# Schedule tables for transposing the second token half of x: turns on the tensor engine, T1 on the vector engine, B22 copies on the scalar engine

A Trainium2 kernel in raw Bass, reviewed for correctness before it was run.

## The reference

~~~python
import math
import jax, jax.numpy as jnp
from jax import lax
import numpy as np
D_MODEL = 2048
BATCH = 1
SEQ = 1024
DEPTH = 1
CHUNK = 64
HEAD_DIM = 64
N_HEADS = 16
N_KV_HEADS = 2
GROUP = N_HEADS // N_KV_HEADS
ATTN_WIDTH = N_HEADS * HEAD_DIM
KV_WIDTH = N_KV_HEADS * HEAD_DIM
WINDOW = 128
WINDOW_CHUNKS = WINDOW // CHUNK
BAND = WINDOW_CHUNKS * CHUNK
N_BUCKETS = 32
MAX_DISTANCE = 128
CONV_WIDTH = D_MODEL // 2
CONV_K = 3
D_MIX = ATTN_WIDTH + CONV_WIDTH
SPLIT_SIZES = (ATTN_WIDTH, KV_WIDTH, KV_WIDTH, ATTN_WIDTH,
               CONV_WIDTH, CONV_WIDTH, CONV_WIDTH, CONV_WIDTH)
SPLIT_POINTS = tuple(int(s) for s in np.cumsum(SPLIT_SIZES)[:-1])
IN_COLS = int(sum(SPLIT_SIZES))
EPS = 1e-6
NEG = -1e30
kernel_name = "hymba_swa_sink_shortconv_t5bias"
def rmsnorm(x, w):
    xf = x.astype(jnp.float32)
    y = xf * lax.rsqrt(jnp.mean(xf * xf, axis=-1, keepdims=True) + EPS)
    return (y * w.astype(jnp.float32)).astype(x.dtype)
def t5_bucket(rel):
    n = -rel
    half = N_BUCKETS // 2
    ret = (n < 0).astype(np.int32) * half
    n = np.abs(n)
    max_exact = half // 2
    nf = np.maximum(n, 1).astype(np.float32)
    large = max_exact + (np.log(nf / max_exact) / math.log(MAX_DISTANCE / max_exact)
                         * (half - max_exact)).astype(np.int32)
    large = np.minimum(large, half - 1)
    return ret + np.where(n < max_exact, n, large).astype(np.int32)
def band_bias(rel_bias):
    i = np.arange(CHUNK)[:, None]
    j = np.arange(BAND)[None, :]
    rel = j - (WINDOW_CHUNKS - 1) * CHUNK - i
    bucket = jnp.asarray(t5_bucket(rel))
    b = jnp.take(rel_bias.astype(jnp.float32), bucket, axis=0)
    return jnp.transpose(b, (2, 0, 1)).reshape(N_KV_HEADS, GROUP, CHUNK, BAND)
def make_band(t):
    parts = []
    for s in reversed(range(WINDOW_CHUNKS)):
        if s == 0:
            parts.append(t)
        else:
            pad = [(0, 0)] * t.ndim
            pad[1] = (s, 0)
            parts.append(jnp.pad(t, pad)[:, :-s])
    return jnp.concatenate(parts, axis=2)
def swa_sink_attention(q, k, v, sinks, rel_bias):
    b_, s_, _ = q.shape
    nc = s_ // CHUNK
    q = q.reshape(b_, nc, CHUNK, N_KV_HEADS, GROUP, HEAD_DIM)
    kb = make_band(k.reshape(b_, nc, CHUNK, N_KV_HEADS, HEAD_DIM))
    vb = make_band(v.reshape(b_, nc, CHUNK, N_KV_HEADS, HEAD_DIM))
    logits = jnp.einsum('bnqkgd,bnskd->bnkgqs', q, kb).astype(jnp.float32)
    logits = logits * (1.0 / math.sqrt(HEAD_DIM)) + band_bias(rel_bias)[None, None]
    key_back = (WINDOW_CHUNKS - 1) - jnp.arange(BAND) // CHUNK
    valid = jnp.arange(nc)[:, None] >= key_back[None, :]
    logits = jnp.where(valid[None, :, None, None, None, :], logits, NEG)
    sink = sinks.astype(jnp.float32).reshape(1, 1, N_KV_HEADS, GROUP, 1, 1)
    m = jnp.maximum(jnp.max(logits, axis=-1, keepdims=True), sink)
    p = jnp.exp(logits - m)
    denom = jnp.sum(p, axis=-1, keepdims=True) + jnp.exp(sink - m)
    p = (p / denom).astype(vb.dtype)
    o = jnp.einsum('bnkgqs,bnskd->bnqkgd', p, vb)
    return o.reshape(b_, s_, ATTN_WIDTH)
def short_gated_conv(h, c_gate, b_gate, conv_w, conv_b):
    u = c_gate * h
    up = jnp.pad(u, ((0, 0), (CONV_K - 1, 0), (0, 0)))
    s_ = u.shape[1]
    y = conv_b
    for t in range(CONV_K):
        y = y + conv_w[t] * up[:, t:t + s_]
    return b_gate * y
def setup_inputs(seed: int = 0) -> dict:
    key = jax.random.key(seed)
    ks = jax.random.split(key, 9)
    f32 = jnp.float32
    x = jax.random.normal(ks[0], (BATCH, SEQ, D_MODEL), f32)
    norm_w = 1.0 + 0.02 * jax.random.normal(ks[1], (DEPTH, D_MODEL), f32)
    w_in = jax.random.normal(ks[2], (DEPTH, D_MODEL, IN_COLS), f32) * D_MODEL ** -0.5
    sinks = jax.random.normal(ks[3], (DEPTH, N_HEADS), f32)
    conv_w = jax.random.normal(ks[4], (DEPTH, CONV_K, CONV_WIDTH), f32) * CONV_K ** -0.5
    conv_b = 0.01 * jax.random.normal(ks[5], (DEPTH, CONV_WIDTH), f32)
    w_out = jax.random.normal(ks[6], (DEPTH, D_MIX, D_MODEL), f32) * D_MIX ** -0.5
    rel_bias = 0.5 * jax.random.normal(ks[7], (N_BUCKETS, N_HEADS), f32)
    final_norm_w = 1.0 + 0.02 * jax.random.normal(ks[8], (D_MODEL,), f32)
    return {"x": x, "norm_w": norm_w, "w_in": w_in, "sinks": sinks,
            "conv_w": conv_w, "conv_b": conv_b, "w_out": w_out,
            "rel_bias": rel_bias, "final_norm_w": final_norm_w}
def reference(x, norm_w, w_in, sinks, conv_w, conv_b, w_out, rel_bias, final_norm_w):
    for l in range(DEPTH):
        hn = rmsnorm(x, norm_w[l])
        proj = jnp.einsum('bsd,de->bse', hn, w_in[l])
        q, k, v, g_attn, h, c_gate, b_gate, g_conv = jnp.split(proj, SPLIT_POINTS, axis=-1)
        attn = swa_sink_attention(q, k, v, sinks[l], rel_bias)
        conv = short_gated_conv(h, c_gate, b_gate, conv_w[l], conv_b[l])
        mixed = jnp.concatenate([attn * jax.nn.silu(g_attn),
                                 conv * jax.nn.silu(g_conv)], axis=-1)
        x = x + jnp.einsum('bse,ed->bsd', mixed, w_out[l])
    return rmsnorm(x, final_norm_w)
_drawn_inputs = setup_inputs
def setup_inputs(seed=0):
    import zlib
    import numpy as np
    out = dict(_drawn_inputs(seed))
    spreads = {}
    factors = {'norm_w': 3.449, 'sinks': 64.0, 'conv_b': 61.587, 'final_norm_w': 8.186, 'rel_bias': 5.706}
    for name, (base, spread) in spreads.items():
        noise = np.random.default_rng([zlib.crc32(name.encode()), seed]).standard_normal(out[name].shape)
        drawn = base * np.exp(spread * noise) if base else spread * noise
        out[name] = __import__('jax').numpy.asarray(drawn.astype(out[name].dtype))
    for name, factor in factors.items():
        out[name] = (out[name] * factor).astype(out[name].dtype)
    return out
~~~

## The kernel before

This version deadlocked:

~~~text
DeadlockException: Deadlock detected!
simulate(): machine quiescent with 41 timeline(s) still parked — deadlock:
  core 0 I-124: parked on SemWait { wait: SyncWait { sync_type: semaphore, id: 135, ant_name: Some("x1_turned"), wait_mode: sem_ge_imm, wait_value: Some(16), wait_reg: None }, receive_overhead_ns: 0 }
  core 0 I-1653: parked on SemWait { wait: SyncWait { sync_type: semaphore, id: 168, ant_name: Some("x_lo_ready"), wait_mode: sem_ge_imm, wait_value: Some(17), wait_reg: None }, receive_overhead_ns: 8 }
  core 0 I-2044: parked on SemWait { wait: SyncWait { sync_type: semaphore, id: 136, ant_name: Some("x1_placed"), wait_mode: sem_ge_imm, wait_value: Some(1), wait_reg: None }, receive_overhead_ns: 4 }
  core 0 I-4065: parked on SemWait { wait: SyncWait { sync_type: semaphore, id: 167, ant_name: Some("x_hi_ready"), wait_mode: sem_ge_imm, wait_value: Some(17), wait_reg: None }, receive_overhead_ns: 7 }
  core 0 I-4067: parked on DeviceAcquire { device: Engine { engine: DVE, component: WAIT_STAGE }, role: OTHER, parts: DeviceParts { mask: 65535, mode: 0 } }
  core 0 I-6991: parked on DeviceAcquire { device: Engine { engine: PE, component: WAIT_STAGE }, role: OTHER, parts: DeviceParts { mask: 65535, mode: 0 } }
  core 0 I-6991: parked on SemWait { wait: SyncWait { sync_type: semaphore, id: 136, ant_name: Some("x1_placed"), wait_mode: sem_ge_imm, wait_value: Some(1), wait_reg: None }, receive_overhead_ns: 29 }
[cut]
~~~

Parts that the change does not touch are left out, as marked.

~~~python
import math
from contextlib import ExitStack
import numpy as np
import concourse.bass as bass
from concourse import mybir
F32 = mybir.dt.float32
F32R = mybir.dt.float32r
ALU = mybir.AluOpType
ACT = mybir.ActivationFunctionType
AX_X = mybir.AxisListType.X
P = 128
D = 2048
S = 1024
CHUNK = 64
HEAD = 64
BAND = 2 * CHUNK
HEADS = 16
KVH = 2
PAIRS = HEADS // KVH // 2
ATTN = HEADS * HEAD
CONV = 1024
TAPS = 3
BUCKETS = 32
MAX_DISTANCE = 128
EPS = 1e-6
NEG = -1e30
SCALE = 1.0 / math.sqrt(HEAD)
REL = 192
LB = BAND + 1
N = 512
ST = S // P
KT = D // P
HK = KT // 2
QP = HK // 2
UNITS = S // CHUNK * KVH
GROUPS = CONV // P
K_ROW = ATTN
V_ROW = ATTN + KVH * HEAD
QKV_TILES = V_ROW // P + 1
GATE_COL = QKV_TILES * P
CONV_COL = GATE_COL + ATTN
GATES, QKV, CONV0, OUT0, OUT1 = 0, 1, 2, 6, 7
BLOCKS = 8
ORDER = [(2, 1, 3, 6, 7, 5, 4)] + [(2, 1, 6, 7, 5, 3, 4)] * 5 + [(1, 2, 3, 6, 7, 5, 4), (2, 1, 6, 7, 5, 3, 4)]
AT = [{p: i for i, p in enumerate(o)} for o in ORDER]
ON_CHIP = (GATES, OUT0)
W_HOME = {1: (0, 0), 2: (0, 1), 3: (0, 1), 6: (0, 0), 7: (0, 0), 5: (1, 0), 4: (1, 1)}
X_HOME = {1: (0, 0), 2: (0, 1), 3: (1, 1), 6: (1, 1), 7: (0, 0), 5: (1, 0), 4: (1, 1)}
WIDE = (4, 5, 4, 4, 4, 4, 4, 4)
LEN = 7 * QP
STEPS = BLOCKS * LEN
NW = 3
XH = 5
TAIL = 3
HALVES = (slice(0, N // 2), slice(N // 2, N))
COPIED = [(o[0], 3, 7) if b in ON_CHIP else (o[0], 6, 7) for b, o in enumerate(ORDER)]
ADDED = [(o[1], 6, 5, 4) if b in ON_CHIP else (o[1], 5, 3, 4) for b, o in enumerate(ORDER)]
QKV_KEYS = (True, False, True, False)
QKV_PARTS = (2, 3, 5, 6)
QKV_STORES = (4, 7, 11, 14)
UNIT0 = CONV0 * LEN + 5
UNIT = 12
OUT0_S12_AT = (0, 1, 4, 5)
CONV_TAPS0_AT = ((2, 1, 1), (2, 1, 3), (2, 2, 1))
CONV_MIX1_AT = ((6, 1, 3), (6, 2, 1), (6, 2, 3))
CONV_MIX0_AT = ((0, 0, 3), (0, 1, 0))
def at(b, p, q=0):
    return b * LEN + AT[b][p] * QP + q
def place(n):
    return n // LEN, ORDER[n // LEN][n % LEN // QP], n % QP
def copy_count(b, p, t):
    return sum(3 * w for w in WIDE[:b]) + COPIED[b].index(p) * WIDE[b] + t + 1
def sum_count(b, p, t):
    return sum(4 * w for w in WIDE[:b]) + ADDED[b].index(p) * WIDE[b] + t + 1
def tiles_done(b, p, t):
    return sum(7 * (w - 1) for w in WIDE[:b]) + AT[b][p] * (WIDE[b] - 1) + t + 1
BANK, BANK_BEFORE = {}, {}
def _banks():
    held, free, loose = {}, [0, 1, 2, 3, 4, 5], []
    for b in range(BLOCKS):
        if b == CONV0:
            free = [k for k in free + loose if k != 5]
            loose = []
        elif b == OUT0:
            free = free + loose + [5, 6, 7]
            loose = []
        for p in ORDER[b]:
            if (b, p) == (GATES, 3):
                free = free + [6, 7]
            if (b, p) == (QKV, 2):
                free = [k for k in free + loose if k < 6]
                loose = []
            goes_on = {6: 1, 7: 6}.get(p)
            if p == 3 and b not in ON_CHIP:
                goes_on = 5
            mine = []
            for t in range(WIDE[b]):
                if goes_on:
                    k = BANK[b, goes_on, t]
                else:
                    if t > 0 and loose:
                        free.append(loose.pop(0))
                    if not free:
                        free.append(loose.pop(0))
                    k = free.pop(0)
                BANK[b, p, t] = k
                BANK_BEFORE[b, p, t] = held.get(k)
                held[k] = (b, p, t)
                mine.append(k)
            free += loose
            loose = []
            if not (p in (1, 6) or (p == 5 and b not in ON_CHIP)):
                loose = mine
_banks()
LAST_BANKS = (BANK[OUT1, 4, 3], BANK[OUT1, 3, 0])
def is_parted(n):
    return n < QP
X_PLACE, X_BEFORE, X_TURN, S_TURN = {}, {}, {}, {}
def x_pair(n):
    return (n + 2) % 4
def _slots():
    holder, loads, stores = {}, {}, {}
    for n in range(STEPS):
        b = n // LEN
        if b in ON_CHIP:
            if n % LEN == 0:
                stores = {}
            for i in range(2):
                l = 2 * (n % LEN) + i
                k = (l + 4) % XH
                X_BEFORE[n, i] = [holder[k]] if k in holder else []
                holder[k] = (n, i)
                if not is_parted(n):
                    stores[k] = stores.get(k, 0) + 1
                S_TURN[n, i] = (k, 16 * stores.get(k, 0))
        else:
            k = x_pair(n)
            places = ((0, 1), (2, 3), (5,), (6,))[k]
            X_BEFORE[n, 0] = [holder[j] for j in places if j in holder]
            for j in places:
                holder[j] = (n, 0)
            loads[k] = loads.get(k, 0) + 1
            X_TURN[n] = 16 * loads[k]
_slots()
BANK0 = (4, 5, 6, 7, 6, 7, 6, 3)
FACTOR_BANK = 7
BANK1 = (2, 3, 6, 7)
TILES1 = (7, 4, 5, 6)
WARM = 10
TURN0_AT = {(2, 3): (0,), (3, 0): (1,), (3, 2): (2,), (4, 0): (3,), (4, 1): (4,), (4, 2): (5,), (4, 3): (6,), (5, 0): (7,)}
PLACE0_AT = {(3, 2): (0, 1), (3, 3): (2,), (4, 1): (3, 4), (4, 3): (5,), (5, 0): (6,), (5, 1): (7,)}
SQUARE_HI_AT = {(0, 1): 0, (0, 3): 1, (1, 0): 2, (1, 1): 3}
SQUARE_LO_AT = {(1, 2): (0,), (2, 0): (1,), (2, 1): (2,)}
SQUARED_BY_DVE = (2, 1)
ADD_SQUARES_AT = {(1, 0): (0,), (1, 3): (1, 2, 3)}
SUM_AT = (3, 0)
VAR0_AT = (2, 2)
FACTORS_AT = (3, 1)
SQUARE_AT = {(3, 0): 7, (3, 3): 4, (4, 1): 5, (4, 2): 6}
VAR_AT = {(3, 1): 7, (4, 0): 4, (4, 2): 5, (4, 3): 6}
SCALE_LO_AT = {(4, 2): 7, (4, 3): 4, (5, 0): 5}
SCALE_FIRST_AT = {(5, 1): 6}
SCALE_HI_AT = {(6, 0): (7, 4, 5, 6)}
TURN1_AT = {(6, 1): (0, 1, 2, 3), (6, 3): (4, 5, 6, 7), (7, 1): (8, 9), (7, 2): (10, 11, 12), (7, 3): (13, 14, 15)}
T1_AT = {(6, 1): (0, 1, 2, 3), (7, 0): (4, 5, 6, 7)}
PLACE1_AT = {(7, 1): (8,), (7, 2): (9, 10, 11), (7, 3): (12, 13), (8, 0): (14, 15)}
OUT_P2_AT = {(4, 0): (0, 1), (4, 1): (2, 3)}
W_HI_AT = {(0, 2): 2, (2, 0): 3, (2, 3): 4, (3, 0): 5, (4, 0): 6, (5, 2): 7, (6, 1): 8, (7, 2): 9}
W_LO_AT = {(0, 2): 2, (2, 0): 3, (2, 3): 4, (3, 1): 5, (4, 1): 6, (5, 3): 7, (7, 0): 8, (7, 3): 9}
W_TABLED = 10
S1_AT = {(5, 0): 0, (7, 0): 1, (7, 2): 2, (8, 0): 3}
S24_AT = {(6, 1): 0, (7, 1): 1, (7, 3): 2, (8, 2): 3}
X_HI_AT = {(0, 2): (4, 5), (1, 1): (6, 7), (3, 2): (8, 9), (4, 0): (10,),
           (4, 1): (11,), (4, 3): (12,), (5, 0): (13,), (5, 1): (14,), (5, 3): (15,), (7, 1): (16,), (7, 2): (17,),
           (7, 3): (18,)}
X_LO_AT = {(0, 2): (4, 5), (1, 1): (6, 7), (3, 2): (8, 9), (4, 0): (10,),
           (4, 2): (11,), (4, 3): (12,), (5, 0): (13,), (5, 1): (14,), (5, 3): (15,), (7, 1): (16,), (7, 2): (17,),
           (7, 3): (18,)}
X_TABLED = 19
B21_AT = {(10, 3): 0, (13, 3): 1, (18, 3): 2, (19, 3): 3}
PARK_AT = {(11, 1): 0, (11, 3): 1, (15, 1): 2, (16, 1): 3, (21, 1): 4, (21, 3): 5, (22, 1): 6, (22, 3): 7}
STAGED = 4
def t5_one_hot():
    rel = np.arange(REL) - (BAND - 1)
    n = -rel
    half = BUCKETS // 2
    ret = (n < 0).astype(np.int32) * half
    n = np.abs(n)
    max_exact = half // 2
    nf = np.maximum(n, 1).astype(np.float32)
    large = max_exact + (np.log(nf / max_exact) / math.log(MAX_DISTANCE / max_exact)
                         * (half - max_exact)).astype(np.int32)
    large = np.minimum(large, half - 1)
    bucket = ret + np.where(n < max_exact, n, large).astype(np.int32)
    return (bucket[None, :] == np.arange(BUCKETS)[:, None]).astype(np.float32)
def build(nc, x, x_t, col_params, sinks, rel_bias, final_norm_w, one_hot, w_blocks, w_more, out):
    ctx = ExitStack()
    with ctx:
        def sem(name):
            return ctx.enter_context(nc.semaphore(name))
        def sb(name, shape, offset, dt=F32):
            return nc.alloc_sbuf_tensor_at(name, shape, dt, offset=16512 + offset)[(slice(None),) * len(shape)]
        qkv_park = nc.dram_tensor("qkv_park", [2, QKV_TILES * P, CHUNK + S], F32, kind="Internal").ap()
        gate_park = nc.dram_tensor("gate_park", [ATTN, S], F32, kind="Internal").ap()
        mix_park = nc.dram_tensor("mix_park", [ATTN + CONV, S], F32, kind="Internal").ap()
        rel_park = nc.dram_tensor("rel_park", [HEADS, CHUNK, REL], F32, kind="Internal").ap()
        x_park = nc.dram_tensor("x_park", [2, LEN, P, 2, 2 * N], F32, kind="Internal").ap()
        y_park = nc.dram_tensor("y_park", [S, 2 * N], F32, kind="Internal").ap()
        KB = 1024
        raw = sb("raw", [P, 2, KT, N], 0)
        e = sb("e", [P, 4, 4, N], 64 * KB)
        Z = 96 * KB
        z = sb("z", [P, 2, KT, N], Z)
        w_ring = sb("w_ring", [P, NW, 2, 2, N], 160 * KB, F32R)
        X = 184 * KB
        x_main = sb("x_main", [P, XH, 2, N], X, F32R)
        x_far = [sb(f"x_far{i}", [P, 2, 2, N], Z + (48 + 8 * i) * KB, F32R) for i in range(2)]
        M = 204 * KB
        ident = sb("ident", [P, P], M)
        cols = sb("cols", [P, (TAPS + 1) * GROUPS + KT], M + 512)
        small = sb("small", [P, 128], M + 704)
        ssq = sb("ssq", [P, ST, 4], M + 1216)
        scratch = sb("scratch", [P, N], M + 1344)
        factor_row = scratch
        x_low = z[:, 1, HK:, :].rearrange("p (t a) c -> p t (a c)", t=4)
        x_tile = {4 + i: [e[:, 1 + i, 2 * c:2 * c + 2, :].rearrange("p t c -> p (t c)") for c in range(2)]
                  for i in range(3)}
        x_tile[7] = [place[:, 1, k:k + 2, :].rearrange("p a c -> p (a c)") for place, k in ((z, 4), (raw, 14))]
        square = z[:, 1, 0:2, :].rearrange("p a c -> p (a c)")
        square_by_dve = raw[:, 1, 10:12, :].rearrange("p a c -> p (a c)")
        squares = [z[:, 1, 2:4, :], raw[:, 1, 12:14, :], e[:, 0, 0:2, :], e[:, 0, 2:4, :]]
        park_stage = [e[:, i, 2 * j:2 * j + 2, :] for i in (1, 3) for j in range(2)]
        taps = cols[:, 0:(TAPS + 1) * GROUPS].rearrange("p (t g) -> p t g", t=TAPS + 1)
        norm_col = cols[:, (TAPS + 1) * GROUPS:]
        x_raw = sb("x_raw", [P, 2, KT, P], Z)
        e_more = sb("e_more", [P, 4, N], Z + 16 * KB)
        stage = sb("stage", [P, 4, N], Z + 24 * KB)
        xw = sb("xw", [P, 2, 2, HK, P], Z + 32 * KB, F32R)
        stage_more = sb("stage_more", [P, N], X + 16 * KB)
        rel_rows = sb("rel_rows", [BUCKETS, HEADS], X + 18 * KB)
        hot_rows = sb("hot_rows", [BUCKETS, REL], X + 18 * KB + 64)
        rel_tab = sb("rel_tab", [HEADS, REL], X + 18 * KB + 832)
        zeros = sb("zeros", [P, CHUNK], X + 18 * KB + 1600)
        bias = sb("bias", [P, HEADS // 2, BAND], Z)
        logits = [sb(f"logits{i}", [P, PAIRS, LB], Z + 4096 + 2080 * i) for i in range(KVH)]
        probs = sb("probs", [P, PAIRS, LB], Z + 8256)
        v_win = sb("v_win", [P, BAND], Z + 10336)
        g_cur = sb("g_cur", [P, PAIRS, CHUNK], Z + 11360)
        o_mix = sb("o_mix", [P, PAIRS, CHUNK], Z + 12384)
        o_lo = sb("o_lo", [P, PAIRS, CHUNK], Z + 13408)
        q_cur = sb("q_cur", [P, PAIRS * 2, CHUNK], Z + 14432, F32R)
        k_cur = sb("k_cur", [P, 2, BAND], Z + 16480, F32R)
        pt_hi = sb("pt_hi", [P, N], Z + 17504, F32R)
        pt_lo = sb("pt_lo", [P, N], Z + 19552, F32R)
        v_cur = sb("v_cur", [P, KVH, 2, HEAD], Z + 21600, F32R)
        u_buf = sb("u_buf", [P, 2, 2 + S], Z + 32 * KB - 32)
        y_buf = sb("y_buf", [P, 2, S], Z + 40 * KB)
        resid = [z[:, 0, 4 * i:4 * i + 4, :] for i in (0, 2, 3, 1)]
        y_back = [raw[:, 1, 0:HK, :].rearrange("p (t a) c -> p t (a c)", t=4),
                  z[:, 1, 0:HK, :].rearrange("p (t a) c -> p t (a c)", t=4)]
        final_row = raw[:, 0, 0:4, :].rearrange("p a c -> p (a c)")
        square_dump = raw[:, 0, 4:6, :].rearrange("p a c -> p (a c)")
        x_ssq = small[:, 0:8]
        x_var = small[:, 8:16]
        x_rstd = small[:, 16:24]
        minus_half = small[:, 24:28]
        x_ssq_lo = small[:, 80:88]
        ones_col = small[:, 88:89]
        table_dump = small[:, 92:96]
        row_min = small[:, 28:32]
        row_sum = small[:, 32:36]
        row_inv = small[:, 36:40]
        y_ssq = small[:, 40:48]
        y_var = small[:, 48:56]
        y_rstd = small[:, 56:64]
        sink_row = small[:, 64:80]
        banks = ctx.enter_context(nc.psum_tensor("banks", [P, 8, N], F32))
        o_ps = banks[:, 5, :].rearrange("p (j a k) -> p a j k", a=2, j=PAIRS)
        logit_ps = banks[:, 6:8, :].rearrange("p b (j c k) -> p (b j) c k", j=PAIRS // 2, c=2)
        pt_ps = banks[:, 6, :]
        v_ps = banks[:, 7, :]
        constants_made = sem("constants_made")
        first_loaded = sem("first_loaded")
        w_first_loaded = sem("w_first_loaded")
        squares_added = sem("squares_added")
        x_part_loaded = [sem(f"x_part_loaded{i}") for i in range(6)]
        z_loaded = [sem(f"z_loaded{i}") for i in range(16)]
        x_squared = sem("x_squared")
        x_var_ready = sem("x_var_ready")
        x_rstd_ready = sem("x_rstd_ready")
        factors_turned = sem("factors_turned")
        factors_ready = sem("factors_ready")
        x_scaled_hi = sem("x_scaled_hi")
        x_scaled_lo = sem("x_scaled_lo")
        x0_turned = sem("x0_turned")
        x0_placed = sem("x0_placed")
        x1_turned = sem("x1_turned")
        x1_placed = sem("x1_placed")
        b21_ready = sem("b21_ready")
        park_hi_ready = sem("park_hi_ready")
        park_lo_ready = sem("park_lo_ready")
        park_stored = sem("park_stored")
        raw_loaded = [sem(f"raw_loaded{i}") for i in range(16)]
        s1_ready = sem("s1_ready")
        s2_ready = sem("s2_ready")
        s3_ready = sem("s3_ready")
        s4_ready = sem("s4_ready")
        t1_ready = sem("t1_ready")
        t2_ready = sem("t2_ready")
        t3_ready = sem("t3_ready")
        t4_ready = sem("t4_ready")
        w_hi_ready = sem("w_hi_ready")
        w_lo_ready = sem("w_lo_ready")
        x_hi_ready = sem("x_hi_ready")
        x_lo_ready = sem("x_lo_ready")
        x_loaded = [sem(f"x_loaded{i}") for i in range(4)]
        x_stored = [[sem(f"x_stored{b}_{i}") for i in range(XH)] for b in ON_CHIP]
        step_done = sem("step_done")
        tile_done = sem("tile_done")
        copy_ready = sem("copy_ready")
        sum_ready = sem("sum_ready")
        gate_tanh = sem("gate_tanh")
        gate_ready = sem("gate_ready")
        gate_stored = [sem(f"gate_stored{i}") for i in range(4)]
        more_loaded = [sem(f"more_loaded{i}") for i in range(4)]
        more_s_ready = sem("more_s_ready")
        more_hi_ready = sem("more_hi_ready")
        more_lo_ready = sem("more_lo_ready")
        qkv_hi_ready = sem("qkv_hi_ready")
        qkv_lo_ready = sem("qkv_lo_ready")
        qkv_stored = sem("qkv_stored")
        rel_loaded = sem("rel_loaded")
        rel_turned = sem("rel_turned")
        rel_copied = sem("rel_copied")
        rel_stored = sem("rel_stored")
        bias_loaded = sem("bias_loaded")
        edges_written = sem("edges_written")
        qk_loaded = sem("qk_loaded")
        v_loaded = sem("v_loaded")
        g_loaded = sem("g_loaded")
        qk_done = sem("qk_done")
        logits_read = sem("logits_read")
        min_ready = sem("min_ready")
        exp_done = sem("exp_done")
        inv_ready = sem("inv_ready")
        probs_ready = sem("probs_ready")
        probs_turned = sem("probs_turned")
        pt_hi_ready = sem("pt_hi_ready")
        pt_lo_ready = sem("pt_lo_ready")
        v_turned = sem("v_turned")
        v_hi_ready = sem("v_hi_ready")
        v_ready = sem("v_ready")
        pv_done = sem("pv_done")
        o_lo_ready = sem("o_lo_ready")
        o_summed = sem("o_summed")
        o_ready = sem("o_ready")
        o_stored = sem("o_stored")
        conv_step = sem("conv_step")
        conv_tanh = sem("conv_tanh")
        conv_stored = [sem(f"conv_stored{h}") for h in range(2)]
        resid_loaded = [sem(f"resid_loaded{i}") for i in range(4)]
        resid_added = [sem(f"resid_added{i}") for i in range(4)]
        y_begun = sem("y_begun")
        y_squared = sem("y_squared")
        y_stored = [sem(f"y_stored{i}") for i in range(4)]
        y_back_loaded = [sem(f"y_back_loaded{i}") for i in range(2)]
# ... lines 367 to 805 left out
        def _(act):
# ... lines 807 to 1037 left out
            for n in range(STEPS):
                b, p, q = place(n)
                i = AT[b][p]
                for quarter in range(4):
# ... lines 1042 to 1082 left out
                    for t in SCALE_HI_AT.get((n, quarter), ()):
                        scale_x_hi(t)
                    for k in PLACE1_AT.get((n, quarter), ()):
                        place_1(k)
                    if (n, quarter) in PARK_AT:
# ... lines 1088 to 1156 left out
        def _(dve):
# ... lines 1158 to 1491 left out
            for n in range(STEPS):
                b, p, q = place(n)
                i = AT[b][p]
                for quarter in range(4):
# ... lines 1496 to 1547 left out
                    if b == GATES:
                        for k in T1_AT.get((n, quarter), ()):
                            t1_from_turn(k)
                        if (n, quarter) in S1_AT:
# ... lines 1552 to 1694 left out
        def _(pe):
# ... lines 1696 to 1814 left out
            def extras(n, quarter):
# ... lines 1816 to 1819 left out
                if (n, quarter) == FACTORS_AT:
                    turn_factors()
                for k in TURN1_AT.get((n, quarter), ()):
                    turn_x1(k)
                if (n, quarter) == (QKV * LEN + 6, 0):
# ... lines 1825 to 1901 left out
_INS = ["sinks", "rel_bias", "final_norm_w"]
def kernel(**inputs):
# ... lines 1904 to 1917 left out
    for name, a in given.items():
        arrays[f"in_{name}_dram"] = a
        args.append(nc.dram_tensor(f"in_{name}_dram", a.shape, _mybir.dt.from_np(a.dtype), kind="ExternalInput").ap())
    args.append(nc.dram_tensor("out_0_dram", (1, S, D), F32, kind="ExternalOutput").ap())
# ... lines 1922 to 1925 left out
~~~

## The change

The kernel multiplies with a seven-product scheme and prepares its x operands during the first block, interleaving transposes and copies with the matmuls by means of (step, quarter) tables. This edit moves the sixteen transposes of the second token half, the eight T1 differences taken from PSUM and the eight B22 copies earlier, each by one quarter. Each B22 tile is then in SBUF in an earlier quarter than the one whose x_hi split reads it, and the four borrowed PSUM banks are released before step 8 starts product 3 in them.

~~~diff
--- before.py
+++ after.py
@@ -160,11 +160,11 @@
 VAR_AT = {(3, 1): 7, (4, 0): 4, (4, 2): 5, (4, 3): 6}
 SCALE_LO_AT = {(4, 2): 7, (4, 3): 4, (5, 0): 5}
 SCALE_FIRST_AT = {(5, 1): 6}
 SCALE_HI_AT = {(6, 0): (7, 4, 5, 6)}
-TURN1_AT = {(6, 1): (0, 1, 2, 3), (6, 3): (4, 5, 6, 7), (7, 1): (8, 9), (7, 2): (10, 11, 12), (7, 3): (13, 14, 15)}
-T1_AT = {(6, 1): (0, 1, 2, 3), (7, 0): (4, 5, 6, 7)}
-PLACE1_AT = {(7, 1): (8,), (7, 2): (9, 10, 11), (7, 3): (12, 13), (8, 0): (14, 15)}
+TURN1_AT = {(6, 0): (0, 1, 2, 3), (6, 2): (4, 5, 6, 7), (7, 0): (8, 9), (7, 1): (10, 11, 12), (7, 2): (13, 14, 15)}
+T1_AT = {(6, 0): (0, 1, 2, 3), (6, 3): (4, 5, 6, 7)}
+PLACE1_AT = {(7, 0): (8,), (7, 1): (9, 10, 11), (7, 2): (12, 13), (7, 3): (14, 15)}
 OUT_P2_AT = {(4, 0): (0, 1), (4, 1): (2, 3)}
 W_HI_AT = {(0, 2): 2, (2, 0): 3, (2, 3): 4, (3, 0): 5, (4, 0): 6, (5, 2): 7, (6, 1): 8, (7, 2): 9}
 W_LO_AT = {(0, 2): 2, (2, 0): 3, (2, 3): 4, (3, 1): 5, (4, 1): 6, (5, 3): 7, (7, 0): 8, (7, 3): 9}
 W_TABLED = 10
~~~

## The check

The check is the build for the chip, then a run in the instruction-level simulator with its race detector on. The run must end, and the outputs must be finite and agree with the reference within bounds. The ways it can end:

A. it passes
B. a data race: two accesses to the same memory (SBUF, PSUM or DRAM) that nothing orders, a PSUM bank conflict among them
C. a semaphore race: a wait that different increments can meet, or an increment or clear that is not ordered with a wait and can change what the wait sees
D. deadlock or hang: instructions wait on each other for ever, whether the build finds the cycle, the simulator stops, or the run times out
E. NaN or inf turns up in an output or on the way
F. wrong values: finite, but they differ from the reference by more than the check allows
G. a read of memory that was never written or still holds another tile's data, or an access out of bounds
H. the build refuses the kernel: no space, an operand or instruction that the hardware rules do not allow, or a check of the builder such as low-precision accumulation
I. the chip stops the program with an error

## The review, before the run

**What stopped the earlier version.** In GATES each step has two x items, `l = 2 * (n % LEN) + i`. Item 16 is therefore step 8, product 3, which is B22 tile k=8. `X_HI_AT` splits it at (7,1), and the parked `x1_placed >= 1` at I-2044 fits that split on the scalar engine. The old `PLACE1_AT` put `place_1(8)` in the same quarter. If the split is emitted in the omitted lines before `place_1`, the engine waits for its own later increment. The other waits follow:
- DVE waits for `x_hi_ready >= 17`.
- The x_park store waits for `x_lo_ready >= 17`.
- PE is at turn 12, waiting for a place.
- A queue waits for `x1_turned >= 16`.

**x_hi against place_1 now.**
- Item 16 at (7,1) needs place 8, now at (7,0).
- Item 17 at (7,2) needs place 9, at (7,1).
- Item 18 at (7,3) needs place 10, at (7,1).
- Items 19 to 23 are split after the table ends, and places 11 to 15 are issued by (7,3).

No tabled split depends on a place in its own quarter any more.

**Turn, T1 and place ring over `BANK1 = (2, 3, 6, 7)`.**
- Turns 0–3 at (6,0) need scaled x. They take it from `SCALE_LO_AT` and `SCALE_FIRST_AT`, issued by (5,1). `SCALE_HI_AT`, which the turns from 8 on need, stays at (6,0) on the scalar engine, and nothing tabled before it needs PE beyond that point.
- T1 0–3 on DVE at (6,0) need those turns.
- Turns 4–7 at (6,2) need T1 0–3.
- T1 4–7 at (6,3) need turns 4–7.
- Turns 8 and 9 at (7,0) need T1 4 and 5. Turns 10 and 11 at (7,1) need T1 6 and 7.
- Turn 12 at (7,1) needs place 8 from (7,0), and place 8 needs turn 8 from PE (7,0).
- Turns 13–15 at (7,2) need places 9–11 from (7,1). Those need turns from (7,0) and (7,1).
- Places 12–15 need turns 12–15, all issued by (7,2).

There is no cycle. The totals are unchanged: 16 turns, 8 T1 and 8 places.

**Side chains.**
- `W_HI_AT` (6,1) item 8 needs S24 quarter 0 from DVE (6,1), which follows T1 0–3.
- W 9 needs S24 quarter 1 from (7,1).
- x slots: items 16, 17 and 18 replace items 11, 12 and 13, which belong to steps 5 and 6. Those steps are finished by (7,0).
- S1 quarter 3 at (8,0) reads raw tiles 14 and 15, where half of x tile 7 lives. Turns now end earlier, so that reload can start earlier.

**PSUM.** `_banks()` gives product 2 banks 0–3, product 1 banks 4, 5, 0, 1 and product 3 banks 2, 3, 6, 7. Turns in steps 6 and 7 avoid the live product 1 banks. The last earlier users of the four banks are `OUT_P2_AT` (4,1) and `PLACE0_AT` (4,3), (5,0) and (5,1), all before (6,0). The omitted waits must still order those readers, since only semaphores separate the engines. The Trainium skill's PSUM page says two engines touching one bank and quadrant together is an error. Places 12–15 now end at (7,3), ahead of step 8.

**SBUF reuse.** T1 4 and 5 overwrite `z[:, 1, 4:6]`, which holds tile 7's first half. T1 5 must follow turns 6 and 7. The earlier run passed this stretch with no race reported, since PE reached turn 12. The edit changes no semaphore, but it moves T1 4–7 across a step boundary on DVE. An ordering that relied on a DVE wait at (7,0) would be lost. B22 lands on `x_low`, and of its readers the first-half turns precede on PE.

**Shapes, dtypes, numerics.** All are untouched. The same values are produced in the same arithmetic order.

**Least trust.** Two places: the hidden wait in `t1_from_turn` for k=5, and everything after `place_1`, because the deadlock kept the earlier run from reaching it. The visible dependencies close, with slack for each x_hi split.

Chances: A 0.64, B 0.10, C 0.02, D 0.12, E 0.02, F 0.05, G 0.03, H 0.01, I 0.01.

Forecast: A

## The result

The version passed the check.

## Why

**The stall that the move removes.** `LEN` is 7 × 4 = 28, so steps 8 to 11 of the first block are product 3. With two x items per step, step 8 holds items 16 and 17. Reading those as B22 tiles 8 and 9 fits the logged counts.

Before the edit, `X_HI_AT` split item 16 at (7, 1), and `PLACE1_AT` issued tile 8 in that same quarter on the scalar engine. The code of the split is in left-out lines and is taken here to run on the same engine. The order inside the quarter is in left-out lines, but the deadlock report points to it:
- I-6991 on PE waits for `x1_placed` to reach 1. That matches turn 12 taking the bank of turn 8, and by then turns 8 to 11 stand earlier in PE's order.
- Place 8 therefore had its turn ahead of PE's stop and still never finished.
- I-2044 waits for the same value. If it is the split, standing before `place_1(8)` on its engine, it waits for a later instruction of that engine.
- The waits for `x_hi_ready >= 17` and `x_lo_ready >= 17` follow from it.

Now the line reads `(7, 0): (8,), (7, 1): (9, 10, 11)`. Tile 8 comes a quarter before item 16, and tile 9 a quarter before item 17 at (7, 2). Moving tile 8 alone would have left tile 9 at (7, 2) beside item 17, so by the same order the engine would have stopped there (not run).

**The bank ring.** `BANK1 = (2, 3, 6, 7)` carries turns in fours.
- Turns 4–7 at (6, 2) follow T1 0–3 at (6, 0).
- Turns 8 and 9 at (7, 0), and 10 and 11 at (7, 1), follow T1 4–7 at (6, 3).
- Turn 12 at (7, 1) follows place 8, which among the turns needs turn 8.
- Turns 13–15 at (7, 2) follow places 9–11, whose turns all stand before turn 12 on PE.

In the visible tables no chain returns to an instruction behind its own waiter.

**Counts.** Each table still lists its items in the same order: 16 turns, 8 T1, 8 places. A semaphore target computed from the item number is unchanged. What moved is the interleaving with the other helpers and with the matmul steps.

**Scaling and first turns.** `SCALE_HI_AT` and the first turns now share quarter (6, 0), but on different engines. PE may wait there for the scaling of earlier quarters; the run shows no cycle.

**Product 3's banks.** `_banks()` gives product 3 banks 2, 3, 6 and 7. Places 14 and 15 now stand at (7, 3), ahead of step 8.

**SBUF under T1.** If T1 goes to its index in `z[:, 1]`, T1 5 lands in `z[:, 1, 5]`, the second part of `x_tile[7][0]`, and must follow turns 4–7. The wait is in left-out lines. The run passed with the race detector on.

**What is not settled.** By the visible tables, moving only the places might also have removed the cycle; whether the turns and T1 had to move was not run. The engine of I-2044 is not printed. The report is cut, so most parked timelines are not seen.

## On a chip

The Trainium skill's PSUM page says that two engines on one bank and quadrant together raise an error on the chip, so the hand-over of banks 2, 3, 6 and 7 among PE, the vector engine and the scalar engine must rest on semaphores and not on timing. The simulator pass supports that, but no chip run is shown. How long PE waits at (6, 0) for the scaling of earlier quarters is also open on hardware; nothing shown measures it.

## The review in hindsight

The forecast was right. The deciding step was mapping step 8 to items 16 and 17 and comparing `X_HI_AT` with `PLACE1_AT`: "No tabled split depends on a place in its own quarter any more." Reading the old report the same way explained the parked `x1_placed >= 1`, and the ring was then walked turn by turn with the new numbers.

One detail concerns the T1 destination. "T1 5 must follow turns 6 and 7" is true as far as it goes. If that slot holds columns 512 to 1023 of tile 7, as the layout suggests, turns 4 and 5 read it too. T1 5 follows those in any case if it takes its difference from turn 5's bank, so the review named the two turns that need a further wait.

The review left 0.12 on deadlock although its walk had closed every visible chain. With the helpers' waits left out, that reserve was fair.

## What to carry to other kernels

When helpers are placed by (step, quarter) tables, compare each consumer's key with its producer's key on the same engine. An equal key is safe only if the loop body emits the producer first. The deadlock report here pointed to one such collision at tile 8, and the old tables had the same shape at tile 9, so move every colliding pair and not only the one that parked. After the move, walk the bank ring again and confirm that each table keeps its item order and totals.
